# A change to a kernel

A Trainium2 kernel in raw Bass. Each change is traced through the code before it is run; then its result is given, and at the end why.

## The inputs

From the reference program:

~~~python
D_MODEL = 1024
BATCH = 1
SEQ = 2048
DEPTH = 1
CHUNK = 64
Q_BLOCK = 128
EPS = 1e-6
N_HEADS_A = 8
N_KV_A = 2
HEAD_DIM = 64
ROT_DIM = HEAD_DIM // 4
ROPE_THETA = 500000.0
N_IDX_HEADS = 8
IDX_DIM = 32
IDX_ROT_DIM = IDX_DIM // 4
TOPK_MAX = 256
WIDTH_A = N_HEADS_A * HEAD_DIM
POOL_WINDOWS = (2, 4, 8, 16)
N_POOL_GROUPS = 4
POOL_GROUP_DIM = 128
WIDTH_B = N_POOL_GROUPS * POOL_GROUP_DIM
N_BRANCHES = 2
SPLIT_SIZES = (
    WIDTH_A,
    N_KV_A * HEAD_DIM,
    N_KV_A * HEAD_DIM,
    N_IDX_HEADS * IDX_DIM,
    IDX_DIM,
    N_IDX_HEADS,
    WIDTH_A,
    WIDTH_B,
    WIDTH_B,
    N_BRANCHES * D_MODEL,
)
D_IN = int(sum(SPLIT_SIZES))
SPLIT_POINTS = [int(s) for s in np.cumsum(SPLIT_SIZES)[:-1]]
N_Q_HEADS = 8
N_KV_HEADS = 2
GQ = N_Q_HEADS // N_KV_HEADS
WINDOW = 128
BLOCK = 128
ROPE_THETA_2 = 10000.0
D_A = N_Q_HEADS * HEAD_DIM
D_KV = N_KV_HEADS * HEAD_DIM
CHUNK_2 = 128
N_GROUPS = 4
D_B = D_MODEL // 2
GROUP_W = D_B // N_GROUPS
NEG = -1e30
def setup_inputs(seed=0):
    out = dict(first_inputs(seed))
    for name, value in second_inputs(seed + 1).items():
        if name != "x":
            out[name + "_2"] = value
    return out
def setup_inputs(seed=0):
    import zlib
    import numpy as np
    out = dict(_drawn_inputs(seed))
    spreads = {}
    factors = {'norm_g': 5.422,
     'merge_bias': 8.0,
     'q_norm_g': 8.0,
     'k_norm_g': 8.0,
     'g_post_2': 33.744,
     'sinks_2': 200.0,
     'ln_v_g_2': 64.0,
     'ln_v_b_2': 200.0,
     'b_ada_2': 8.0,
     'g_pre_2': 8.0,
     'b_s_2': 33.89,
     'w_proj_a_2': 6.49}
    for name, (base, spread) in spreads.items():
        noise = np.random.default_rng([zlib.crc32(name.encode()), seed]).standard_normal(out[name].shape)
        drawn = base * np.exp(spread * noise) if base else spread * noise
        out[name] = __import__('jax').numpy.asarray(drawn.astype(out[name].dtype))
    for name, factor in factors.items():
        out[name] = (out[name] * factor).astype(out[name].dtype)
    return out
~~~

## The kernel

This version passes the check below. Parts that the changes do not touch are left out, as marked.

~~~python
from contextlib import ExitStack
import numpy as np
import concourse.bass as bass
from concourse import mybir
ALU = mybir.AluOpType
ACT = mybir.ActivationFunctionType
F32 = mybir.dt.float32
F32R = mybir.dt.float32r
BF16 = mybir.dt.bfloat16
F16 = mybir.dt.float16
I32 = mybir.dt.int32
U32 = mybir.dt.uint32
AX = mybir.AxisListType.X
DS = bass.ds
P = 128
# ... lines 16 to 19 left out
BANK = 512
# ... lines 21 to 36 left out
Q2, K2, V2, ZA2, UB2, VB2, ZB2, GA2 = 0, 512, 640, 768, 1280, 1792, 2304, 2816
# ... lines 38 to 44 left out
    for theta, half in FREQS:
        out.append(np.float32(theta) ** (-np.arange(half, dtype=np.float32) / np.float32(half)))
    return [float(v) for v in np.concatenate(out)]
class Counter:
    def __init__(self, eng, sem, base=0):
        self.eng, self.sem, self.base, self.n = eng, sem, base, 0
    def __call__(self, ins):
        ins.then_inc(self.sem, 1)
        self.n += 1
        self.eng.wait_ge(self.sem, self.base + self.n)
def f32(ap):
    return ap.bitcast(F32)
# ... lines 57 to 63 left out
def constants(c, sb, sem):
# ... lines 65 to 92 left out
    def rows_waited(eng):
        eng.wait_ge(rows_loaded, 16 * 7)
# ... lines 95 to 157 left out
KH = KD // 2
Y11, S1, S2, Y12, S3, S4, Y22 = range(7)
READ = (Y11, Y12, Y22, S1, S2, S3, S4)
NEEDED = (Y11, S1, S2, Y12, S4, S3, Y22)
def apart(i):
    return (i % 2 * (T // 2) + i // 2) * P
def token_blocks(c, stack, tag):
    sb, _, _ = c.alloc(stack, tag)
    low, high = [], []
    for m in range(7):
# ... lines 168 to 173 stand in the diff
        raw = []
        for m in range(7):
            raw.append(sb(f"raw{m}", [P, KH, BANK], F32))
            sb(f"beside{m}", [P, KH, BANK], F32)
        return raw, sb("w_raw", [P, 2, KD, P], F32)
def load_token_block(c, sp, half, b):
    sp.dma_start(c.h_raw[b][:], c.h2[READ.index(b), :, :, half * BANK:(half + 1) * BANK].rearrange("k p t -> p k t")
                 ).then_inc(c.h2_loaded[b], 16)
def load_pair(c, sp, *columns):
    for j, col in enumerate(columns):
        sp.dma_start(c.w2_raw[:, j], c.w_in_2[0, :, col:col + P].rearrange("(k p) n -> p k n", p=P)).then_inc(c.w2_loaded, 16)
OPEN = 4
RING = KD + KD // 2
def merge_raw(c, tag):
    with ExitStack() as shared:
        sb, _, _ = c.alloc(shared, tag)
        return sb("w_raw", [P, KD, D], F32), sb("in_raw", [P, RING, BANK], F32)
NQ = 3
def first_keys(c, stack, tag):
    sb, _, _ = c.alloc(stack, tag)
# ... lines 194 to 204 left out
    sp.dma_start(v[:, 4 * n:4 * n + 4].rearrange("p t g w -> p t (g w)"), c.v1[4 * n:4 * n + 4].rearrange("t p n -> p t n")
                 ).then_inc(c.v_loaded, 16)
def load_merge_weights(c, sp, n, second, landed):
# ... lines 208 to 218 stand in the diff
    def step(u):
        for offset, stage in stages:
            t = u - offset
            if 0 <= t < T:
                stage(t, t % 2, t // 2)
    for u in range(first):
        step(u)
        if u == 1 and weights:
            weights()
        if u == 2 and later:
            later()
    if eng is not None:
        with eng.Fori(0, turns) as i:
# ... lines 232 to 242 left out
def phase_tokens(c, stack, second):
    SCALE, H, PROJECT, HEADS, PACK, TURN = range(6)
    nc = c.nc
    sb, ps, sem = c.alloc(stack, "t2" if second else "t1")
# ... lines 247 to 252 left out
        half = HD // 2
    else:
        pieces = [(0, 0, 3 * THIRD)]
        banks = [(b * THIRD, b * BANK, THIRD) for b in range(3)]
        width = 3 * THIRD
        half = HD // 8
# ... lines 259 to 264 stand in the diff
    w_lo = sb("w_lo", [P, KD, width], F32R)
    x_in = sb("x_in", [P, 2, D], F32)
    xs = sb("xs", [P, 2, D], F32)
# ... lines 268 to 280 left out
    if second:
# ... lines 282 to 289 left out
        h_sums = sb("h_sums", [P, 4, KH, P], F32)
# ... lines 291 to 320 left out
    def done(eng, name, t):
        eng.wait_ge(s[name], t + 1 + SEED)
    def reuse(eng, name, t, depth):
        eng.wait_ge(s[name], t + 1 + SEED - depth)
# ... lines 325 to 328 left out
    def rotate(step, x, tmp, t, lo, n, heads):
# ... lines 330 to 335 left out
        nc.vector.tensor_tensor(a, tmp[:, 0], tmp[:, 1], ALU.subtract)
# ... lines 337 to 341 left out
    with nc.Block() as block:
        @block.sync
        def _(sp):
# ... lines 345 to 372 left out
            def store_h(t, slot, used):
                if second:
# ... lines 375 to 378 left out
                    else:
                        sp.dma_start(c.h2[2, :, :, DS(used * P, P)].rearrange("k p t -> p k t"), h32[:, slot, KH:]
# ... lines 381 to 409 left out
                                 f32(qiT[:, slot]).rearrange("p h t -> p (h t)")).then_inc(out_stored[slot], 16)
            def ahead(turn):
                if turn == H + 1:
# ... lines 413 to 422 stand in the diff
                rows_waited(sp)
            for slot in (0, 1):
                sp.wait_ge(h_stored[slot], 16 * (1 + (second and slot)) * T // 2)
# ... lines 426 to 428 left out
        def _(pool):
# ... lines 430 to 450 left out
            def h_low(t, slot, used):
                done(pool, "hi_done", t)
                nc.gpsimd.tensor_tensor(hT[:, slot, 1], h32[:, slot if second else 0], f32(hT[:, slot, 0]), ALU.subtract
# ... lines 454 to 471 left out
            def pack_low(t, slot, used):
                done(pool, "pack_hi", t)
                for g in range(NKV):
                    last = nc.gpsimd.tensor_tensor(k_pack[:, g, 1], spread(qn[:, slot, NH + g, :], 1, 2), f32(k_pack[:, g, 0]),
                                                   ALU.subtract)
                last.then_inc(s["lo_pool"], 1)
            if second:
                pipeline(pool, [(SCALE, inverse_norm), (H, h_low), (PACK, pack_low), (HEADS, head_norms)], setup_masks)
            else:
                pipeline(pool, [(SCALE, inverse_norm), (HEADS, head_norms), (H, h_low), (PACK, pack_low)], setup_masks)
        @block.scalar
        def _(act):
            def split_weights():
                for k in range(KD):
                    act.wait_ge(w_loaded[k], 16 * len(pieces))
                    nc.scalar.activation(w_hi[:, k, :], w_raw[:, k, :], ACT.Copy).then_inc(w_hi_done, 1)
            def setup_high():
                if second:
                    act.wait_ge(setup_pe, 1)
                    nc.scalar.activation(wsT[:, 0], pk_ps[:, 0:4, :], ACT.Copy).then_inc(setup_pe, 1)
# ... lines 492 to 499 left out
            def h_high(t, slot, used):
# ... lines 501 to 504 left out
                nc.scalar.activation(hT[:, slot, 0], h32[:, slot if second else 0], ACT.Copy).then_inc(s["hi_done"], 1)
            def projected(t, slot, used):
# ... lines 507 to 510 left out
                if second:
                    nc.scalar.activation(pj[:, slot, 0:768], pj_ps[:, 0:768], ACT.Copy)
                    nc.scalar.activation(pj[:, slot, 768:1280], pj_ps[:, 1024:1536], ACT.Gelu
                                         ).then_inc(s["pj_done"], 1)
                else:
                    nc.scalar.activation(pj[:, slot, :].rearrange("p (b w) -> p b w", b=3),
                                         pj_ps[:].rearrange("p (b w) -> p b w", b=3)[:, :, 0:THIRD], ACT.Copy
# ... lines 518 to 530 left out
            def pack_high(t, slot, used):
# ... lines 532 to 536 left out
                nc.scalar.activation(q_pack[:, :, 0, :], qn[:, slot, 0:NH, :], ACT.Copy)
                nc.scalar.activation(k_pack[:, :, 0], spread(qn[:, slot, NH:QK, :], 2, 2), ACT.Copy)
                values = pj[:, slot, V1:V1 + NKV * HD].rearrange("p (g w) -> p g w", g=NKV)
                last = nc.scalar.activation(v[:, slot], values, ACT.Copy)
                if not second:
                    qi = pj[:, slot, QI1:KI1].rearrange("p (h w) -> p h w", h=IH)
                    nc.scalar.activation(qi_pack[:, :, :, 0, :], spread(qi, 2, 2), ACT.Copy)
                    last = nc.scalar.activation(ki_pack[:, 0], spread(pj[:, slot, KI1:WI1], 1, 2), ACT.Copy)
                last.then_inc(s["pack_hi"], 1)
            def spatial_high(t, slot, used):
                done(act, "vn_done", t)
                reuse(act, "turned_b", t, 1)
                nc.scalar.activation(vn[:, 0], gv[:], ACT.Copy).then_inc(s["vnhi_done"], 1)
            def turned_q(t, slot, used):
# ... lines 551 to 553 left out
                nc.scalar.activation(qT[:, slot], pk_ps[:, 0:NH, :], ACT.Copy).then_inc(s["out_act_a"], 1)
            def turned_qi(t, slot, used):
                done(act, "turned_b", t)
                nc.scalar.activation(qiT[:, slot], pk_ps[:, 0:IH, :], ACT.Copy).then_inc(s["out_act_b"], 1)
# ... lines 558 to 563 stand in the diff
        @block.vector
        def _(dve):
            if not second:
                frequencies(dve)
            def split_weights():
                for k in range(KD):
                    dve.wait_ge(w_hi_done, k + 1)
                    nc.vector.tensor_tensor(w_lo[:, k, :], w_raw[:, k, :], f32(w_hi[:, k, :]),
                                            ALU.subtract).then_inc(w_lo_done, 1)
            def setup_low():
                if second:
                    dve.wait_ge(setup_pe, 2)
                    nc.vector.tensor_tensor(wsT[:, 1], pk_ps[:, 0:4, :], f32(wsT[:, 0]), ALU.subtract).then_inc(setup_pe, 1)
# ... lines 577 to 603 left out
            def sum_tokens(t, slot, used):
# ... lines 605 to 610 left out
                y11, y12, y21, y22 = h32[:, 0, 0:KH], h32[:, 0, KH:], h32[:, 1, 0:KH], h32[:, 1, KH:]
                s1, s2, s3, s4 = [h_sums[:, b] for b in range(4)]
                nc.vector.tensor_tensor(s1, y21, y22, ALU.add)
                step(nc.vector.tensor_tensor(s3, y11, y21, ALU.subtract))
                step(nc.vector.tensor_tensor(s2, y22, s3, ALU.subtract))
                nc.vector.tensor_tensor(s4, y12, s2, ALU.subtract).then_inc(h_summed, 1)
# ... lines 617 to 619 left out
            def heads(t, slot, used):
# ... lines 621 to 624 left out
                if second:
# ... lines 626 to 638 left out
                    nc.vector.tensor_tensor(qs[:, :, 0:half], rot[:, 0], rot[:, 1], ALU.subtract)
# ... lines 640 to 663 left out
            def pack_low(t, slot, used):
# ... lines 665 to 667 left out
                if second:
                    nc.vector.tensor_tensor(q_pack[:, :, 1, :], qs[:, 0:NH, :], f32(q_pack[:, :, 0, :]), ALU.subtract)
                    done(dve, "vnhi_done", t)
                    nc.vector.tensor_tensor(vn[:, 1], gv[:], f32(vn[:, 0]), ALU.subtract).then_inc(s["lo_dve"], 1)
                else:
                    nc.vector.tensor_tensor(q_pack[:, :, 1, :], qs[:, 0:NH, :], f32(q_pack[:, :, 0, :]), ALU.subtract)
                    qi3 = pj[:, slot, QI1:KI1].rearrange("p (h w) -> p h w", h=IH)
                    nc.vector.tensor_tensor(qi_pack[:, :, :, 1, :], spread(qi3, 2, 2), f32(qi_pack[:, :, :, 0, :]),
                                            ALU.subtract)
                    nc.vector.tensor_tensor(ki_pack[:, 1], spread(pj[:, slot, KI1:WI1], 1, 2), f32(ki_pack[:, 0]),
                                            ALU.subtract).then_inc(s["lo_dve"], 1)
# ... lines 679 to 687 left out
                                            ).then_inc(s["out_dve_b"], 1)
                else:
                    nc.vector.tensor_copy(kiT[:, slot], pk_ps[:, IH, :]).then_inc(s["out_dve_b"], 1)
# ... lines 691 to 696 stand in the diff
        @block.tensor
        def _(pe):
            def turn_spatial():
# ... lines 700 to 759 left out
            pipeline(pe, [(TURN, turn_heads), (H, turn_x), (PROJECT, project_first), (TURN, turn_rest), (PROJECT, project_rest)])
# ... lines 761 to 769 left out
def phase_first(c, stack):
    nc = c.nc
    sb, ps, sem = c.alloc(stack, "p1")
# ... lines 773 to 784 left out
        half, at = divmod(n, N_HALF)
# ... lines 786 to 798 left out
    HEADS = [[(b, i, k0, min(KEYS, (i + 1) * P - k0), h) for b, i in enumerate(tiles) for k0 in range(0, (i + 1) * P, KEYS)
# ... lines 800 to 823 left out
    with ExitStack() as shared:
        c.first_keys = first_keys(c, shared, "a1n")
# ... lines 826 to 863 left out
    def wait_freed(eng, n):
        if unit_of(n)[3] == "z":
            eng.wait_ge(mul_done, zs(n + 1))
        else:
            eng.wait_ge(evac_done, n + 1)
    def wait_split(eng, m):
        eng.wait_ge(w_lo_done[m % SLOTS_W], m // SLOTS_W + 1)
    with nc.Block() as block:
        @block.sync
        def _(sp):
# ... lines 874 to 942 left out
            for b in range(-2, NB):
# ... lines 944 to 947 left out
                elif last + b < N_UNITS:
# ... lines 949 to 960 left out
        def _(pool):
# ... lines 962 to 964 left out
            for m in range(2 * CHUNKS):
                if not in_index(m):
# ... lines 967 to 970 left out
                    for k in range(0, KD, 2):
                        last = nc.gpsimd.tensor_tensor(w_lo[:, m % SLOTS_W, k:k + 2], w_raw[:, m % 2, k:k + 2],
                                                       f32(w_hi[:, m % SLOTS_W, k:k + 2]), ALU.subtract)
                    last.then_inc(w_lo_done[m % SLOTS_W], 1)
        @block.scalar
        def _(act):
            def split(m):
# ... lines 978 to 980 left out
                nc.scalar.activation(w_hi[:, m % SLOTS_W], w_raw[:, m % 2], ACT.Copy).then_inc(w_hi_done, 1)
            def unit(n):
# ... lines 983 to 988 left out
                if kind == "u":
                    nc.scalar.activation(o_sb[:, n % NO], pr[n % NPR][:], ACT.Copy).then_inc(evac_done, 1)
# ... lines 991 to 1042 left out
        def _(dve):
# ... lines 1044 to 1130 left out
            def mask_keep(half, b, step):
# ... lines 1132 to 1134 left out
                nc.vector.scalar_tensor_tensor(out=keep[:, 0:n], in0=ranks[:, 0:n], scalar=room[:, b:b + 1], in1=side[:, e % 2, 0:n],
                                               op0=ALU.is_le, op1=ALU.subtract).then_inc(tied, 1)
# ... lines 1137 to 1220 left out
def phase_attention(c, stack):
    nc = c.nc
    sb, ps, sem = c.alloc(stack, "a1")
    PAIRS = REP // 2
# ... lines 1225 to 1227 left out
    c.merge_raw = merge_raw(c, "r1")
# ... lines 1229 to 1242 left out
    aT = sb("aT", [P, 2, PAIRS, P], F32)
# ... lines 1244 to 1256 left out
    scored, read, maxed, negated, exped = sem("scored"), sem("read"), sem("maxed"), sem("negated"), sem("exped")
# ... lines 1258 to 1265 left out
    SCALE = HD ** -0.5
# ... lines 1267 to 1276 left out
    N_TURNS = len(TURNS)
# ... lines 1278 to 1310 left out
        for turn, (i, _) in enumerate(TURNS):
# ... lines 1312 to 1326 left out
    SCORES_AT, EXPS_AT, INVERTS_AT = feeding()
# ... lines 1328 to 1332 left out
        turn, j = TILES[m]
# ... lines 1334 to 1340 left out
    with nc.Block() as block:
# ... lines 1342 to 1530 left out
        def _(act):
# ... lines 1532 to 1542 left out
            def copy_keys(n):
# ... lines 1544 to 1546 left out
                nc.scalar.activation(pt[:, n % NPT], t_ps[n % NT][:], ACT.Copy).then_inc(copied, 1)
# ... lines 1548 to 1634 left out
def phase_output(c, stack, second):
    nc = c.nc
    sb, ps, sem = c.alloc(stack, "o2" if second else "o1")
# ... lines 1638 to 1662 left out
    w_landed, a_landed = c.ahead[second]
    w_loaded, w_hi_done, w_lo_done = w_landed + [sem(f"w_loaded{n}") for n in range(OPEN, KD)], sem("w_hi_done"), sem("w_lo_done")
    raw_loaded = a_landed + [sem(f"raw_loaded{x}") for x in range(KB, RING)]
# ... lines 1666 to 1697 left out
    def wait_low(eng, x):
        if x in ON_DVE:
            eng.wait_ge(lo_done[0], ON_DVE.index(x) + 1)
        else:
            eng.wait_ge(lo_done[1], x + 1 - sum(y in ON_DVE for y in range(x)))
# ... lines 1703 to 1706 left out
    with nc.Block() as block:
# ... lines 1708 to 1796 left out
        def _(pool):
            def low(t):
                pool.wait_ge(y_hi_done, t + 1)
                nc.gpsimd.tensor_tensor(y_lo[:, t % 2], tile(t), f32(y_hi[:, t % 2]), ALU.subtract).then_inc(y_lo_done, 1)
# ... lines 1801 to 1807 left out
            for k in range(1, KD - 1, 2):
                pool.wait_ge(wo_hi_done, k + 1)
                nc.gpsimd.tensor_tensor(part(w_lo, k), part(w_raw, k), f32(part(w_hi, k)), ALU.subtract
# ... lines 1811 to 1821 left out
        def _(act):
            def high(t):
# ... lines 1824 to 1828 left out
                nc.scalar.activation(y_hi[:, t % 2], tile(t), ACT.Copy).then_inc(y_hi_done, 1)
            def high_weights(n):
                act.wait_ge(w_loaded[n], 32)
                nc.scalar.activation(part(w_hi, n), part(w_raw, n), ACT.Copy).then_inc(w_hi_done, 1)
            high_weights(0)
            for x in range(GROUPS * KD):
# ... lines 1835 to 1842 left out
                elif x < RING:
# ... lines 1844 to 1851 left out
                nc.scalar.activation(in_hi[:, x % RING], raw(x), ACT.Copy).then_inc(hi_done, 1)
            high(0)
            high(1)
            for k in range(KD):
                act.wait_ge(wo_loaded[k], 16)
                nc.scalar.activation(part(w_hi, k), part(w_raw, k), ACT.Copy).then_inc(wo_hi_done, 1)
# ... lines 1858 to 1869 left out
        def _(dve):
            def low_weights(k):
                dve.wait_ge(wo_hi_done, k + 1)
                nc.vector.tensor_tensor(part(w_lo, k), part(w_raw, k), f32(part(w_hi, k)), ALU.subtract
                                        ).then_inc(wo_lo_done[k], 1)
            def low_merge(n):
                dve.wait_ge(w_hi_done, n + 1)
                nc.vector.tensor_tensor(part(w_lo, n), part(w_raw, n), f32(part(w_hi, n)), ALU.subtract).then_inc(w_lo_done, 1)
            def low_input(x):
                dve.wait_ge(hi_done, x + 1)
                nc.vector.tensor_tensor(in_lo[:, x], raw(x), f32(in_hi[:, x]), ALU.subtract).then_inc(lo_done[0], 1)
            step = Counter(dve, chain)
            def pool(r, g):
# ... lines 1883 to 1888 left out
                else:
                    step(nc.vector.tensor_tensor_scan(run, u[:, HALO:], u[:, HALO - width:HALO - width + BANK],
                                                      carry[:, g:g + 1] if r else 0.0, ALU.add, ALU.subtract))
# ... lines 1892 to 1896 left out
                step(nc.vector.scalar_tensor_tensor(out=u[:, HALO:], in0=run, scalar=1.0 / width, in1=u[:, HALO:],
                                                    op0=ALU.mult, op1=ALU.subtract))
# ... lines 1899 to 1975 left out
        def _(pe):
            def branch(u, half):
                tg, dc = divmod(u, KD)
                cols = slice(dc * P, (dc + 1) * P)
# ... lines 1980 to 1993 left out
            def pool_map(r, g):
# ... lines 1995 to 1998 left out
                elif r:
# ... lines 2000 to 2030 left out
            for t in range(T):
# ... lines 2032 to 2038 left out
                for j, k in order:
                    o, cols = b_ps[t % NO][:, j], slice(j * KB, (j + 1) * KB)
# ... lines 2041 to 2047 left out
def phase_second(c, stack):
    nc = c.nc
    sb, ps, sem = c.alloc(stack, "p2")
    w_dram = c.w_in_2
    KINDS = [("z", 0), ("z", 2)] + [("b", k) for k in range(4)] + [("g", k) for k in range(0, GATES, 2)]
    N_KINDS = len(KINDS)
    N_PAIRS = 2 * N_KINDS
    PRODUCTS = 7
    N_HALF = N_KINDS * PRODUCTS
    N = N_PAIRS * PRODUCTS
    P1, P5, P6, P2, P7, P3, P4 = range(PRODUCTS)
    X11, X22, X12, X21 = range(4)
    SLOTS_W, NX, NSIG = 6, 6, 2
    def order_of(p):
        before = [(p - 1, P4)] if p else []
        return [(p, P1)] + before + [(p, x) for x in (P5, P6, P2, P3, P7)]
    SEQUENCE = [product for p in range(N_PAIRS) for product in order_of(p)] + [(N_PAIRS - 1, P4)]
    AT = {product: q for q, product in enumerate(SEQUENCE)}
    def start(p):
        return PRODUCTS * p - 1
    def kind_of(p):
        return KINDS[p % N_KINDS]
    def column(p, j):
# ... lines 2071 to 2073 left out
        return (ZA2 if kind == "z" else GA2) + (k + j) * P
# ... lines 2075 to 2093 left out
    HALF_PAIRS = REP // 2
    WIN = 2 * P
    TURNS = [(i, g) for i in range(T) for g in range(NKV)]
    N_TURNS = len(TURNS)
    HALF_TURNS = N_TURNS // 2
# ... lines 2099 to 2106 stand in the diff
        return sum(len(key_tiles(i)) for i, _ in TURNS[:turn])
    def turn_at(q, first):
        half, at = divmod(q, N_HALF)
        r, rest = divmod(at - first, EVERY)
# ... lines 2111 to 2117 stand in the diff
    w_sum = []
    with ExitStack() as shared:
        for n in range(SLOTS_W):
            w_sum.append(c.alloc(shared, "p2s")[0](f"w_sum{n}", [P, KH, P], F32))
    w_lo = [sb(f"w_lo{n}", [P, KH, P], F32R) for n in range(SLOTS_W)]
    w_last = sb("w_last", [P, KH, P], F32)
# ... lines 2124 to 2139 left out
    aT = sb("aT", [P, 2, HALF_PAIRS, P], F32)
    pr = [ps(f"pr{n}", [P, BANK]) for n in range(3)]
    s_ps = ps("s_ps", [P, REP, WIN])
# ... lines 2143 to 2149 stand in the diff
    stored = [sem(f"stored{n}") for n in range(NX)]
    sv_loaded = [sem("sv_even"), sem("sv_odd")]
    tile_loaded, z_loaded = [sem("tile_even"), sem("tile_odd")], [sem("zl_even"), sem("zl_odd")]
    a_stored = [sem("as_even"), sem("as_odd")]
    scored, read, peaked, negated, exped = sem("scored"), sem("read"), sem("peaked"), sem("negated"), sem("exped")
# ... lines 2155 to 2158 left out
    SIGNED = [(p, x) for p in range(N_PAIRS) for x in {"z": (X11, X12, X22, X21), "b": (X12, X22), "g": ()}[kind_of(p)[0]]]
    def wait_signed(eng, n):
        p, x = SIGNED[n]
        if kind_of(p)[0] == "z":
            eng.wait_ge(finished, finished_at(p, x))
        else:
            eng.wait_ge(signed, 2 * pairs_before(p, "b") + 1 + (x == X22))
    SPLIT_STEPS = {P1: -2, P5: -1, P6: 0, P2: 0, P3: 1, P7: 2, P4: 5}
    SPLITS = sorted((start(p) + (step if p or i else -4), i, p, pos) for p in range(N_PAIRS)
                    for i, (pos, step) in enumerate(SPLIT_STEPS.items()))
    SPLIT = {(p, pos): n for n, (_, _, p, pos) in enumerate(SPLITS)}
    SUM_STEPS = {P5: -1, P6: 0, P7: 1}
    SUMMED = {P5: 1, P6: 2, P4: 2, P7: 3}
    def splits_at(q):
        return [(p, pos) for at, _, p, pos in SPLITS if at == q]
    def sums_at(q):
        return [(p, pos) for p in range(max(0, q // PRODUCTS - 1), min(N_PAIRS, q // PRODUCTS + 3))
                for pos, step in SUM_STEPS.items() if start(p) + step == q]
    def raw_weights(pos):
        return {P1: w_raw[:, 0, 0:KH], P2: w_raw[:, 0, KH:], P3: w_raw[:, 1, KH:], P4: w_last[:]}.get(pos)
    def pairs_at(q, *after):
        return [p for p in range(N_PAIRS) if any(q == AT[p, pos] + lag for pos, lag in after)]
    def token_steps(q, lead):
        steps = []
# ... lines 2183 to 2189 stand in the diff
        n = item(p, x) - NX
        if n >= 0:
            before, y = divmod(n, 4)
            if is_u(before, y):
                eng.wait_ge(finished, finished_at(before, X12 if y == X11 else X22))
            else:
                eng.wait_ge(stored[n % NX], 16 * stores_before(n + NX))
    def wait_complete(eng, p, x):
        if kind_of(p)[0] == "g":
            eng.wait_ge(acted, acted_at(p, x))
        else:
            eng.wait_ge(finished, finished_at(p, x))
    def wait_block(eng, n):
        if n >= SLOTS_W:
            eng.wait_ge(product_done, n - SLOTS_W + 1)
    with nc.Block() as block:
        @block.sync
        def _(sp):
            def load_w(p):
                sp.wait_ge(w_summed, 3 * p)
                sp.wait_ge(w_lo_done, SPLIT[p - 1, P3] + 1)
                load_pair(c, sp, column(p, 0), column(p, 1))
# ... lines 2212 to 2245 left out
            def store_a(turn):
                i, g = TURNS[turn]
                sp.wait_ge(gated, turn + 1)
                sp.dma_start(c.aT[2 * g:2 * g + 2, :, apart(i):apart(i) + P].rearrange("c p t -> p c t"), aT[:, turn % 2]
                             ).then_inc(a_stored[turn % 2], 16)
            def stores(q):
                for p in pairs_at(q, (P2, 3), (P2, 4)):
                    if q == AT[p, P2] + (3 if kind_of(p)[0] == "g" else 4):
                        store(p, X11)
                for p in pairs_at(q, (P3, 3), (P3, 4), (P3, 5)):
                    if q == AT[p, P3] + {"g": 3, "z": 4, "b": 5}[kind_of(p)[0]]:
                        store(p, X12)
                for p in pairs_at(q, (P4, 2)):
                    if kind_of(p)[0] != "b":
                        store(p, X22)
                for p in pairs_at(q, (P4, 2), (P4, 3)):
                    if q == AT[p, P4] + (2 if kind_of(p)[0] == "g" else 3):
                        store(p, X21)
                for p in pairs_at(q, (P4, 4)):
# ... lines 2265 to 2268 left out
            for q in range(N + 5):
                if q % PRODUCTS == 2 and (q + 1) // PRODUCTS + 1 < N_PAIRS:
                    load_w((q + 1) // PRODUCTS + 1)
                stores(q)
                for p in pairs_at(q, (P6, 1)):
# ... lines 2274 to 2284 stand in the diff
                turn = turn_at(q, SCORES_AT + 4)
                if turn is not None:
                    load_z(turn)
                turn = turn_at(q, WEIGH_AT + 1)
                if turn is not None:
                    store_a(turn)
            for n in range(NX):
                sp.wait_ge(stored[n], 16 * stores_before(4 * N_PAIRS + (n - 4 * N_PAIRS) % NX))
# ... lines 2293 to 2295 left out
        def _(pool):
            def low_weights(p, pos):
                n = AT[p, pos] % SLOTS_W
# ... lines 2299 to 2309 stand in the diff
                nc.gpsimd.tensor_tensor(prob[:, s, :, lo:], prob[:, s, :, lo:], spread(inv[:, s], 2, WIN - lo), ALU.mult
                                        ).then_inc(normed, 1)
            for q in range(-5, N):
                for p, pos in splits_at(q):
# ... lines 2314 to 2320 stand in the diff
        @block.scalar
        def _(act):
            def high_weights(p, pos):
                n = AT[p, pos]
                if pos in SUMMED:
                    act.wait_ge(w_summed, 3 * p + SUMMED[pos])
                else:
                    act.wait_ge(w_loaded, 32 * (p + 1))
# ... lines 2329 to 2339 stand in the diff
                act.wait_ge(product_done, q + 1)
                wait_free(act, p, x)
                nc.scalar.activation(slot(p, x), pr[b if x == X22 else a][:], ACT.Copy).then_inc(kept, 1)
            def act_on(p, x):
                kind = kind_of(p)[0]
                if x == X21:
                    act.wait_ge(product_done, AT[p, P4] + 1)
# ... lines 2347 to 2354 left out
                elif kind == "g":
# ... lines 2356 to 2370 left out
            def copy_keys(turn):
                for j in range(len(key_tiles(TURNS[turn][0]))):
# ... lines 2373 to 2376 left out
                    nc.scalar.activation(pt[:, n % NT], t_ps[n % 2][:], ACT.Copy).then_inc(copied, 1)
            for q in range(-5, N + 3):
                for x, pos in ((X11, P1), (X22, P5), (X12, P6)):
                    for p in pairs_at(q, (pos, 1)):
                        keep(p, x)
                for x, pos, lag in ((X11, P2, 2), (X12, P3, 2), (X22, P7, 2), (X21, P4, 1)):
                    for p in pairs_at(q, (pos, lag)):
                        act_on(p, x)
                for pos in range(PRODUCTS):
                    if q == AT[N_KINDS - 1, pos] + 1:
                        act.wait_ge(product_done, q)
                        load_token_block(c, act, 1, pos)
# ... lines 2389 to 2395 stand in the diff
                turn = turn_at(q, SCORES_AT + 1)
                if turn is not None:
                    exponentials(turn)
        @block.vector
        def _(dve):
            step = Counter(dve, chain_w)
            def sum_weights(p, pos):
                n = AT[p, pos]
                w11, w12, w21, w22 = w_raw[:, 0, 0:KH], w_raw[:, 1, 0:KH], w_raw[:, 0, KH:], w_raw[:, 1, KH:]
# ... lines 2405 to 2407 left out
                if pos == P5:
                    ins = nc.vector.tensor_tensor(out, w12, w11, ALU.subtract)
                elif pos == P7:
                    ins = nc.vector.tensor_tensor(out, w22, w12, ALU.subtract)
                else:
                    step(nc.vector.tensor_tensor(out, w22, w12, ALU.subtract))
                    step(nc.vector.tensor_tensor(out, out, w11, ALU.add))
                    if p:
# ... lines 2416 to 2426 stand in the diff
                bank = {X11: third, X22: a, X12: b}[x]
                dve.wait_ge(product_done, q + 1)
                dve.wait_ge(kept, 3 * p + 1 + (X11, X22, X12).index(x))
# ... lines 2430 to 2454 left out
            def scores(turn):
# ... lines 2456 to 2470 left out
                nc.vector.tensor_tensor(sink_d[:, s], sink, peak[:, s], ALU.subtract)
# ... lines 2472 to 2478 left out
            def finish(turn):
# ... lines 2480 to 2484 left out
                nc.vector.tensor_tensor(aT[:, s].rearrange("p c t -> p (c t)"), o_ps[:], z[:, s].rearrange("p c t -> p (c t)"),
                                        ALU.mult).then_inc(gated, 1)
            for q in range(-5, N + 5):
                for x, pos in ((X11, P2), (X12, P3), (X22, P7)):
# ... lines 2489 to 2492 left out
                for x, pos, lag in ((X11, P2, 3), (X12, P3, 3), (X22, P7, 3), (X21, P4, 2)):
                    for p in pairs_at(q, (pos, lag)):
                        finish_first(p, x)
                for x, pos, lag in ((X12, P3, 4), (X22, P4, 3)):
                    for p in pairs_at(q, (pos, lag)):
                        finish_second(p, x)
                turn = turn_at(q, SCORES_AT)
                if turn is not None:
                    scores(turn)
                turn = turn_at(q, SCORES_AT + 2)
                if turn is not None:
# ... lines 2504 to 2510 stand in the diff
        @block.tensor
        def _(pe):
            def product(q):
# ... lines 2514 to 2516 left out
                bank = {P1: a, P5: b, P6: a, P2: third, P7: a, P3: b, P4: a}[pos]
                if pos == P1 and p:
                    pe.wait_ge(added, 3 * (p - 1) + 1)
                elif pos == P5 and p:
                    pe.wait_ge(added, 3 * (p - 1) + 2)
                elif pos == P6:
                    pe.wait_ge(kept, 3 * p + 1)
                elif pos == P2 and p:
# ... lines 2525 to 2528 left out
                elif pos == P3:
                    pe.wait_ge(kept, 3 * p + 2)
                elif pos == P7:
                    pe.wait_ge(kept, 3 * p + 3)
                elif pos == P4:
# ... lines 2534 to 2536 left out
                opens = pos in (P1, P5, P2)
                for k in range(KH):
                    if p % N_KINDS == 0 and k % 2 == 0:
                        pe.wait_ge(h_lo_done[pos], 2 * half + k // 2 + 1)
                    hi, lo = h_high[pos][:, k], h_low[pos][:, k]
# ... lines 2542 to 2544 left out
                    last = nc.tensor.matmul(pr[bank][:], wl, hi, start=False, stop=k == KH - 1, skip_group_check=True)
                last.then_inc(product_done, 1)
# ... lines 2547 to 2569 left out
            def weigh(turn):
# ... lines 2571 to 2574 left out
                for j, kt in enumerate(tiles):
# ... lines 2576 to 2578 left out
                    for half, p in ((0, slice(0, HD)), (1, slice(HD, P))):
# ... lines 2580 to 2582 left out
            for q in range(N):
                turn = turn_at(q, KEYS_AT)
                if turn is not None:
                    turn_keys(turn)
                turn = turn_at(q, WEIGH_AT)
                if turn is not None:
                    weigh(turn)
                turn = turn_at(q, SCORES_AT)
# ... lines 2591 to 2594 left out
def build_program(nc, ins, out):
# ... lines 2596 to 2600 left out
    def alloc(stack, prefix):
        def sb(name, shape, dt):
            return stack.enter_context(nc.sbuf_tensor(f"{prefix}_{name}", shape, dt))
        def ps(name, shape):
            return stack.enter_context(nc.psum_tensor(f"{prefix}_{name}", shape, F32))
        def sem(name):
            return nc.alloc_semaphore(f"{prefix}_{name}")
# ... lines 2608 to 2613 left out
    c.h2 = dram("s_h2", [7, KH, P, SEQ // 2])
# ... lines 2615 to 2622 left out
    c.zuT = dram("s_zuT", [12, P, SEQ])
    c.gT = dram("s_gT", [16, P, SEQ])
    c.aT = dram("s_aT", [4, P, SEQ])
    c.bT = dram("s_bT", [4, P, SEQ])
# ... lines 2627 to 2632 stand in the diff
                [nc.alloc_semaphore(f"a_landed{second}{n}") for n in range(OPEN)]) for second in range(2)]
    with ExitStack() as keep:
        sb, _, _ = alloc(keep, "keep")
        c.ident = sb("ident", [P, P], F32)
# ... lines 2637 to 2646 left out
        for name, shape in (("lnv", (2, BANK)), ("sin", (T, NF)), ("cos", (T, NF)), ("qk_g", (NH + NKV, HD))):
# ... lines 2648 to 2652 left out
            elif name == "sin":
                c.sin = view
            elif name == "cos":
# ... lines 2656 to 2672 left out
        for name in PHASES:
            with nc.cleanup_on_exit(), ExitStack() as stack:
                steps[name](c, stack)
# ... lines 2676 to 2678 left out
def kernel(**inputs):
# ... lines 2680 to 2683 left out
    for name in INPUTS:
        a = np.ascontiguousarray(inputs[name])
# ... lines 2686 to 2691 left out
~~~

## The check

Each version is built for the chip and then run in the instruction-level simulator with its race detector on. The run must end, and the outputs must be finite and agree with the reference within bounds. A version can fail by a data race, a semaphore race, a deadlock, NaN or inf, wrong values, a read of memory that it has not written, or a refusal by the build. The simulator fills memory that was never written with NaN and refuses most reads of bytes that still belong to an earlier tile.

## Change 1, to the kernel above

~~~diff
--- before.py
+++ after.py
@@ -168,6 +168,17 @@
         low.append(sb(f"low{m}", [P, KH, BANK], F32R))
         high.append(sb(f"high{m}", [P, KH, BANK], F32R))
     return low, high
+def high_tokens(c, act, half, b):
+    act.wait_ge(c.h2_loaded[b], 16 * (half + 1))
+    for k in range(2):
+        ks = slice(2 * k, 2 * k + 2)
+        act.activation(c.h_high[b][:, ks], c.h_raw[b][:, ks], ACT.Copy).then_inc(c.h_hi_done[b], 1)
+def low_tokens(c, eng, half, b):
+    for k in range(2):
+        ks = slice(2 * k, 2 * k + 2)
+        eng.wait_ge(c.h_hi_done[b], 2 * half + k + 1)
+        eng.tensor_tensor(c.h_low[b][:, ks], c.h_raw[b][:, ks], f32(c.h_high[b][:, ks]), ALU.subtract
+                         ).then_inc(c.h_lo_done[b], 1)
 def token_raw(c, tag):
     with ExitStack() as shared:
         sb, _, _ = c.alloc(shared, tag)
@@ -208,11 +219,13 @@
     for half, w in enumerate((c.w_proj_a_2, c.w_proj_b_2) if second else (c.w_branch_a, c.w_branch_b)):
         sp.dma_start(c.merge_raw[0][:, half * KD // 2:(half + 1) * KD // 2, n * P:(n + 1) * P],
                      w[0, :, n * P:(n + 1) * P].rearrange("(k p) n -> p k n", p=P)).then_inc(landed, 16)
-def load_merge_ahead(c, sp, second):
+def load_merge_ahead(c, sp, second, weights=True, inputs=True):
     w_landed, a_landed = c.ahead[second]
     for n in range(OPEN):
-        load_merge_weights(c, sp, n, second, w_landed[n])
-        sp.dma_start(c.merge_raw[1][:, n], c.aT[n][:, 0:BANK]).then_inc(a_landed[n], 16)
+        if weights:
+            load_merge_weights(c, sp, n, second, w_landed[n])
+        if inputs:
+            sp.dma_start(c.merge_raw[1][:, n], c.aT[n][:, 0:BANK]).then_inc(a_landed[n], 16)
 def pipeline(eng, stages, weights=None, later=None, ending=None):
     first = max(offset for offset, _ in stages)
     turns = (T - first) // 2
@@ -259,6 +272,8 @@
     QK = NH + NKV
     if second:
         c.h_raw, c.w2_raw = token_raw(c, "t2n")
+        with ExitStack() as shared:
+            c.h_low, c.h_high = token_blocks(c, shared, "t2h")
     w_hi = sb("w_hi", [P, KD, width], F32R)
     with ExitStack() as shared:
         w_raw = c.alloc(shared, "t2r" if second else "t1r")[0]("w_raw", [P, KD, width], F32)
@@ -413,10 +428,12 @@
                     done(sp, "proj_done", T - 1)
                     for slot in (0, 1):
                         sp.wait_ge(h_stored[slot], 16 * (1 + slot) * T // 2)
-                    for b in NEEDED:
+                    load_token_block(c, sp, 0, Y11)
+                    load_token_block(c, sp, 0, S1)
+                    load_pair(c, sp, ZA2, ZA2 + P)
+                elif turn == TURN - 1:
+                    for b in NEEDED[2:]:
                         load_token_block(c, sp, 0, b)
-                        if b == Y11:
-                            load_pair(c, sp, ZA2, ZA2 + P)
             pipeline(None, [(SCALE - 1, next_x), (TURN, store_turned), (H, store_h),
                             (PACK, store_v)], ending=ahead if second else None)
             if not second:
@@ -558,6 +575,8 @@
             if second:
                 pipeline(act, [(TURN, turned_q), (SCALE, squares), (H, h_high), (PACK, spatial_high), (PACK, pack_high),
                                (HEADS, head_squares), (PROJECT, projected)], split_weights, setup_high)
+                for b in (Y11, S1):
+                    high_tokens(c, nc.scalar, 0, b)
             else:
                 pipeline(act, [(TURN, turned_q), (HEADS, head_squares), (SCALE, squares), (H, h_high), (TURN, turned_qi),
                                (PACK, pack_high), (PROJECT, projected)], split_weights, setup_high)
@@ -691,6 +710,8 @@
             if second:
                 pipeline(dve, [(TURN, turned_k), (PACK, spatial), (H, h), (SCALE, scaled), (TURN, turned_rest), (PACK, pack_low),
                                (HEADS, heads), (H, sum_tokens)], split_weights, setup_low)
+                for b in (Y11, S1):
+                    low_tokens(c, nc.vector, 0, b)
             else:
                 pipeline(dve, [(TURN, turned_k), (HEADS, sums), (H, h), (SCALE, scaled), (HEADS, heads), (TURN, turned_rest),
                                (PACK, pack_low)], split_weights, setup_low)
@@ -2099,8 +2120,8 @@
     SCALE = HD ** -0.5
     NT = 2
     SCORES_AT, EVERY = 10, 5
-    ON_POOL = (P7, P4)
-    KEYS_AT, WEIGH_AT = SCORES_AT + EVERY, SCORES_AT + EVERY + 2
+    ON_POOL = (P7,)
+    KEYS_AT, WEIGH_AT = SCORES_AT + EVERY + 1, SCORES_AT + EVERY + 3
     def key_tiles(i):
         return [i - 1, i] if i else [0]
     def keys_before(turn):
@@ -2111,7 +2132,8 @@
         return half * HALF_TURNS + r if rest == 0 and 0 <= r < HALF_TURNS else None
     c.merge_raw = merge_raw(c, "r2")
     h_raw = c.h_raw
-    h_low, h_high = token_blocks(c, stack, "p2n")
+    sb("h_place", [P, 7, 2, KH, BANK], F32)
+    h_low, h_high, h_lo_done = c.h_low, c.h_high, c.h_lo_done
     sb("w_place", [P, 2, KD, P], F32)
     w_raw, w_loaded = c.w2_raw, c.w2_loaded
     w_hi = [sb(f"w_hi{n}", [P, KH, P], F32R) for n in range(SLOTS_W)]
@@ -2143,7 +2165,6 @@
     t_ps = [ps(f"t_ps{n}", [P, REP, P]) for n in range(2)]
     o_ps = ps("o_ps", [P, HALF_PAIRS * P])
     w_summed, w_hi_done, w_lo_done = sem("w_summed"), sem("w_hi_done"), sem("w_lo_done")
-    h_hi_done, h_lo_done = [sem(f"h_hi_done{b}") for b in range(7)], [sem(f"h_lo_done{b}") for b in range(7)]
     chain_w = sem("chain_w")
     product_done, kept, added, acted, signed = sem("product_done"), sem("kept"), sem("added"), sem("acted"), sem("signed")
     finished, half_done = sem("finished"), sem("half_done")
@@ -2183,7 +2204,7 @@
         for half in range(2):
             for pos in range(PRODUCTS):
                 n = AT[half * N_KINDS, pos]
-                if q == (n - PRODUCTS + lead + 3 if half else n - 5 + lead):
+                if (half or pos not in (P1, P5)) and q == (n - PRODUCTS + lead + 3 if half else n - 3 + lead):
                     steps.append((half, pos))
         return steps
     def wait_free(eng, p, x):
@@ -2274,11 +2295,14 @@
                     if kind_of(p)[0] == "b":
                         load_sv(p, X11)
                         load_sv(p, X21)
-                if q == AT[N_PAIRS - 1, P7] + 1:
+                if q == AT[N_PAIRS - 1, P5] + 1:
+                    sp.wait_ge(product_done, q)
+                    load_merge_ahead(c, sp, True, inputs=False)
+                if q == AT[N_PAIRS - 1, P6] + 1:
                     sp.wait_ge(product_done, q)
                     for s in (0, 1):
                         sp.wait_ge(a_stored[s], 16 * GROUPS * NKV // 2)
-                    load_merge_ahead(c, sp, True)
+                    load_merge_ahead(c, sp, True, weights=False)
                 turn = turn_at(q, SCORES_AT + 2)
                 if turn is not None and turn % 2 == 0 and 2 <= turn // 2 + 1 < T:
                     load_tile(turn // 2 + 1)
@@ -2299,11 +2323,6 @@
                 pool.wait_ge(w_hi_done, SPLIT[p, pos] + 1)
                 raw = w_sum[n][:] if raw_weights(pos) is None else raw_weights(pos)
                 nc.gpsimd.tensor_tensor(w_lo[n][:], raw, f32(w_hi[n][:]), ALU.subtract).then_inc(w_lo_done, 1)
-            def low_tokens(half, b):
-                for k in range(2):
-                    pool.wait_ge(h_hi_done[b], 2 * half + k + 1)
-                    nc.gpsimd.tensor_tensor(h_low[b][:, 2 * k:2 * k + 2], h_raw[b][:, 2 * k:2 * k + 2],
-                                            f32(h_high[b][:, 2 * k:2 * k + 2]), ALU.subtract).then_inc(h_lo_done[b], 1)
             def normalise(turn):
                 s, lo = turn % 2, 0 if TURNS[turn][0] else P
                 pool.wait_ge(inv_done, turn + 1)
@@ -2314,7 +2333,7 @@
                     low_weights(p, pos)
                 for half, pos in token_steps(q, 1):
                     if pos in ON_POOL:
-                        low_tokens(half, pos)
+                        low_tokens(c, nc.gpsimd, half, pos)
                 turn = turn_at(q, SCORES_AT + 2)
                 if turn is not None:
                     normalise(turn)
@@ -2329,11 +2348,6 @@
                 wait_block(act, n)
                 raw = w_sum[n % SLOTS_W][:] if raw_weights(pos) is None else raw_weights(pos)
                 nc.scalar.activation(w_hi[n % SLOTS_W][:], raw, ACT.Copy).then_inc(w_hi_done, 1)
-            def high_tokens(half, b):
-                act.wait_ge(c.h2_loaded[b], 16 * (half + 1))
-                for k in range(2):
-                    nc.scalar.activation(h_high[b][:, 2 * k:2 * k + 2], h_raw[b][:, 2 * k:2 * k + 2], ACT.Copy
-                                         ).then_inc(h_hi_done[b], 1)
             def keep(p, x):
                 q = AT[p, (P1, P5, P6)[x]]
                 a, b, _ = banks(p)
@@ -2389,7 +2403,7 @@
                 for p, pos in splits_at(q):
                     high_weights(p, pos)
                 for half, pos in token_steps(q, 0):
-                    high_tokens(half, pos)
+                    high_tokens(c, nc.scalar, half, pos)
                 turn = turn_at(q, KEYS_AT)
                 if turn is not None:
                     copy_keys(turn)
@@ -2416,11 +2430,6 @@
                         dve.wait_ge(w_lo_done, SPLIT[p - 1, P4] + 1)
                     ins = nc.vector.tensor_tensor(w_last[:], w21, out, ALU.subtract)
                 ins.then_inc(w_summed, 1)
-            def low_tokens(half, b):
-                for k in range(2):
-                    dve.wait_ge(h_hi_done[b], 2 * half + k + 1)
-                    nc.vector.tensor_tensor(h_low[b][:, 2 * k:2 * k + 2], h_raw[b][:, 2 * k:2 * k + 2],
-                                            f32(h_high[b][:, 2 * k:2 * k + 2]), ALU.subtract).then_inc(h_lo_done[b], 1)
             def add(p, x):
                 a, b, third = banks(p)
                 q = AT[p, {X11: P2, X22: P7, X12: P3}[x]]
@@ -2504,7 +2513,7 @@
                     invert(turn)
                 for half, pos in token_steps(q, 1):
                     if pos not in ON_POOL:
-                        low_tokens(half, pos)
+                        low_tokens(c, nc.vector, half, pos)
                 turn = turn_at(q, WEIGH_AT)
                 if turn is not None:
                     finish(turn)
@@ -2627,6 +2636,8 @@
     c.x = c.x.rearrange("o s d -> (o s) d")
     c.k_loaded, c.v_loaded = nc.alloc_semaphore("k_loaded"), nc.alloc_semaphore("v_loaded")
     c.h2_loaded = [nc.alloc_semaphore(f"h2_loaded{b}") for b in range(7)]
+    c.h_hi_done = [nc.alloc_semaphore(f"h_hi_done{b}") for b in range(7)]
+    c.h_lo_done = [nc.alloc_semaphore(f"h_lo_done{b}") for b in range(7)]
     c.w2_loaded = nc.alloc_semaphore("w2_loaded")
     c.q_loaded = [nc.alloc_semaphore(f"q_loaded{n}") for n in range(NQ)]
     c.ahead = [([nc.alloc_semaphore(f"w_landed{second}{n}") for n in range(OPEN)],
~~~

### Trace

1. Diff inventory.
 - `high_tokens`/`low_tokens` become shared functions over `c.h_raw`, `c.h_high`, `c.h_low`, `c.h_hi_done`, `c.h_lo_done`.
 - `load_merge_ahead` gains `weights` and `inputs`.
 - `phase_tokens` (second) allocates and frees "t2h" blocks before `w_hi`.
 - SP `ahead`: Y11, S1 and the weight pair stay at turn H+1; the other five blocks move to TURN-1.
 - ACT and DVE split Y11 and S1 after their t2 pipelines.
 - `ON_POOL` loses P4; `KEYS_AT` goes 15 to 16, `WEIGH_AT` 17 to 18.
 - `h_place` replaces the p2n blocks; 14 semaphores become global.
 - `token_steps` skips P1 and P5 in half 0 and uses n-3.
 - Merge weights are loaded after P5, merge inputs after P6.

2. Addresses. KH = 4, so one block is 4*512*4 = 8 KiB. `token_raw` puts raw m at 16m KiB and beside m at 16m+8, then frees all. `token_blocks` then starts at the same base: low m at 16m, high m at 16m+8. So low0 0-8, high0 8-16, low1 16-24, high1 24-32. `h_place` is 7*2*4*512*4 = 114688 bytes, exactly the 112 KiB of the seven block pairs, and it sits where they sat, ahead of `w_place`. The views `c.h_low` and `c.h_high` therefore keep their bytes in phase second, and `w_place` does not move.

3. Does the early split overwrite something live in t2? The second phase's columns reach 1280 (`pj[:, slot, 768:1280]`), so `w_hi` is 8*1280*4 = 40 KiB at 0-40, and blocks 0 and 1 lie wholly inside it. Its last reader is the projection of token tile T-1. ACT's write of high0 follows `act.wait_ge(c.h2_loaded[b], 16)`, and that load is issued after `done(sp, "proj_done", T - 1)`. DVE's own reads of `w_hi` in `split_weights` feed those projections. The chain proj_done, SP, DMA, ACT orders it.

4. In-place low. low0 shares raw0's bytes. For k=0, ACT reads raw[:, 0:2], increments `h_hi_done` to 1; DVE waits 1, then reads and writes the same elements. For k=1 the wait is 2. Input and output have identical patterns, so no element is read after replacement. DVE's read of DMA data is ordered through ACT's wait. The operands are SBUF only, legal for ACT, DVE and GpSimd.

5. Can t2 hang? The pipeline's last offset is TURN=5. With T tiles, `store_turned` reaches T-1 at u=T+4, so a tail counter of five turns includes 4 = TURN-1. The tail's call itself is left out. Turn 2 already worked there. ACT and DVE wait only after their pipelines, for loads issued at turn 2; neither SP, PE nor Pool needs anything from these additions. Moving five loads later only weakens their overlap with older t2 tensors. `h_stored` is awaited before Y11, and SP order keeps that wait ahead of the others.

6. Semaphore values across phases. Half 0 leaves `h_hi_done[0..1]` = 2 and `h_lo_done[0..1]` = 2. PE's first product waits `h_lo_done[0]` for 1 and 2: met. Half 1 waits `h_hi_done` 3 and 4 and PE waits 3 and 4: consistent. The semaphores are allocated outside the phase cleanup, beside `h2_loaded`, whose count already crosses from t2. P4's lows are now all on DVE and P7's all on Pool, so each semaphore has one incrementing engine. The total semaphore count cannot be formed from the printed lines.

7. New `token_steps`, half 0. SEQUENCE gives AT: P1 0, P5 1, P6 2, P2 3, P3 4, P7 5, (1,P1) 6, P4 7. ACT highs: P6 at -1, P2 0, P3 1, P7 2, P4 4. Lows: DVE P6 at 0, P2 1, P3 2, P4 5; Pool P7 at 3. DVE step 0 comes before its waits on product 2, so PE's product 2 is fed. ACT step 4 `keep`s products at most 3, so P4's high is ready before product 7. All steps lie within range(-5, ...). None is dropped.

8. Half 1 for P4: n = AT[14,P4] = 105. ACT reloads at q=AT[13,P4]+1=99 after `product_done`>=99, highs at 101, DVE low at 102, PE product 105. Product 98, the old block's last reader, is done. No cycle appears: DVE step 102 waits on ACT step 101 and on no later step.

9. Attention timing. Half length is 98, HALF_TURNS 16. Keys at 16+5r, last 91; weigh 18+5r, last 93; `store_a` 19+5r, last 94. All below 98, so no turn is lost. Turn r+2's exponentials come at 21+5r, after keys at 16+5r. The next `copy_keys` is at 21+5r, after weigh at 18+5r. `load_z` at 14+5r precedes finish at 18+5r. The body of `load_tile` is left out; even if it waited on the weigh one step ahead, pair weights are loaded at 7p-5 and first used at 7p-3, which leaves SP room.

10. The earlier merge loads. For p=27: P1 188, P4 of 26 at 189, P5 190, P6 191. `merge_raw` has weights at 0-32 KiB and in_raw[n] at 32+2n. At q=191 `product_done`>=191 means P1 and P5 are finished, so blocks 0 and 1 (0-32 KiB) are dead. At q=192 P6 is finished; inputs n=0..3 fill 32-40 KiB, which is low2, block P6. Exactly matched.

11. Is the `a_stored` wait satisfiable at q=192? `store_a(31)` falls at 98+19+75 = 192, later in the same iteration than the wait. A wait for all 16 stores per slot would hang. The count is `16 * GROUPS * NKV // 2`; phase_output walks `GROUPS * KD` chunks of BANK, and 2048/512 gives GROUPS = 4, so 64, four stores per slot. Fifteen or more are issued. GROUPS' own definition is left out, so this rests on that use.

12. Is 64 enough for correct data? Columns 0:512 hold i=0,2,4,6, i.e. turns up to 13, the seventh store of each slot. SP has passed `gated`>=31 by then, and `aT` has two slots, so DVE's finish must have awaited far later stores; that wait is in left-out lines. The one-store shift from q=195 to 192 leaves a margin of over ten turns.

13. Weighing: no fault survives. The riskiest access is the early write of high/low 0 and 1 over t2's `w_hi`, closed by `done(sp, "proj_done", T - 1)` before the load. The next is the `a_stored` wait ahead of the last store, closed by its count of 64. The forecast is a pass, with residual doubt on the unseen GROUPS, `load_tile` and semaphore total.

Verdict before the run: it passes the check (chance of passing: 82 in 100).

### Result

The version read memory that it had not written, or went out of bounds.

~~~text
RuntimeError: Attempt to read data for psum tensor p2_o_ps (id: 31) accessed memory that's potentially conflicting with
  - t2_pk_ps (line 2614, 
~~~

## Trying a fix

The message, cut after "line 2614,", says that a read of `p2_o_ps` met bytes last owned by `t2_pk_ps`, so `o_ps` was read before phase second wrote it. The printed reader is `finish` on DVE, whose loop starts at q=-5. There `divmod(-5, 98)` gives half=-1, at=93. With `WEIGH_AT` = 18, 93-18 = 75 gives r=15, rest=0, so `turn_at` returns -16+15 = -1, not None. `finish(-1)` runs first; its left-out waits, likely turn-based, are then already met. With 17, 76 left rest 1. The line that moved `WEIGH_AT` set this off; step 9 missed negative q. At 93 to 97, firsts 10, 11, 12 and 16 give no r below 16 with rest 0, so only `finish` slips. The repair must reject negative q; in `turn_at` it covers every engine and keeps the new schedule.

~~~diff
--- before.py
+++ after.py
@@ -2130,5 +2130,5 @@
         half, at = divmod(q, N_HALF)
         r, rest = divmod(at - first, EVERY)
-        return half * HALF_TURNS + r if rest == 0 and 0 <= r < HALF_TURNS else None
+        return half * HALF_TURNS + r if q >= 0 and rest == 0 and 0 <= r < HALF_TURNS else None
     c.merge_raw = merge_raw(c, "r2")
     h_raw = c.h_raw
~~~

Negative q now yields None, so DVE runs `finish` for turns 0 to 31 only and `gated` counts 32. For q from 196 on, at is 0 to 4, below every first used, so the tail stays empty. No semaphore, address or space total changes. The remaining doubt is a fault hidden behind this early read: the left-out waits of `load_tile` with the later weigh, or the merge loads near the end. The traced orders make a pass likely. Chance of passing: 86 in 100.

The patched version passed the check.

The run confirms that the early read is gone and that no further fault hid behind it; the patched version was not run on a chip. The patch cures the fault: the stray call no longer occurs, while turns 0 to 31 keep their steps. It adds no wait and gives up no part of the change. The try guessed at the left-out waits of `finish`, marked with "likely". No other printed place needs mending.

## Why change 1 failed

The deciding rule is Python's floor division: a negative step belongs to half -1, and `0 <= r < HALF_TURNS` bounds r but not half. Before the change the differences for q = -5 to -1 were 76 to 80. Their only multiple of 5 is 80, giving r = 16, which the bound rejects. That accident protected the passing kernel.

A chip would be harmed too, by the code (not run): the stray turn writes `aT` slot 1, if the left-out `s` is `turn % 2` as in `store_a`, and does `.then_inc(gated, 1)`. SP's `sp.wait_ge(gated, turn + 1)` is then met one turn early throughout, so `store_a` can send out a tile before its real product exists.

The trace in hindsight. Step 9 went wrong. It listed "weigh 18+5r, last 93" and concluded "no turn is lost". It checked that wanted turns still occur, and assumed that no extra turn appears. It never put the negative steps of `for q in range(-5, N + 5)` through `turn_at`, although step 7 cited range(-5, ...) for the token splits. The step's own number was the clue: 93 is what q = -5 becomes modulo 98.

The other callers with negative steps are clean. Offsets 10, 11, 12 and 16 leave differences of 83 to 87, 82 to 86, 81 to 85 and 77 to 81. Their only multiples of 5 are 85 and 80, giving r = 17 or 16.

In step 12, `gated` at 31 proves only 30 finished turns in the failing version, because the count runs one ahead; the step's margin of over ten turns survives that. In the patched version the count is exact. The block addresses of steps 2 and 10, the semaphore values of step 6 and the split steps of step 7 recount correctly.

To carry over. When a schedule offset, its period or a loop's bounds change, put every step outside the scheduled range, negative ones included, through the modular turn function for every caller. Check that no unwanted turn appears, by a guard or by the numbers, as well as that all wanted turns occur.
